# A change to a kernel

A Trainium2 kernel in raw Bass for eight cores. Each change is traced through the code before it is run; then its result is given, and at the end why.

## The inputs

From the reference program:

~~~python
D_MODEL = 1024
BATCH = 16
SEQ = 2048
DEPTH = 1
DEC_BATCH = 128
DEC_SEQ = 8
PAST_LEN = 16384
PAGE_SIZE = 128
N_HEADS = 8
QK_NOPE = 64
QK_ROPE = 32
QK_HEAD = QK_NOPE + QK_ROPE
V_HEAD = 64
Q_LORA = 384
KV_LORA = 256
ROPE_THETA = 10000.0
ATTN_SCALE = QK_HEAD ** -0.5
Q_BLOCK = 128
CONV_DIM = 512
CONV_WIDTH = 3
D_FF = int(math.ceil(8 * D_MODEL / 3 / 256)) * 256
ALPHA = (2.0 * DEPTH) ** 0.25
BETA = (8.0 * DEPTH) ** -0.25
LN_EPS = 1e-5
RMS_EPS = 1e-6
SPLITS = [Q_LORA, Q_LORA + KV_LORA, Q_LORA + KV_LORA + QK_ROPE, Q_LORA + KV_LORA + QK_ROPE + 3 * CONV_DIM]
N_IN = SPLITS[-1] + 2 * D_MODEL
def setup_inputs(seed: int = 0) -> dict:
    key = jax.random.key(seed)
    ks = jax.random.split(key, 32)
    n_pages = PAST_LEN // PAGE_SIZE
    n_pool = -(-5 * DEC_BATCH * n_pages // 4)
    L = DEPTH
    def nrm(k, shape, scale):
        return jax.random.normal(k, shape, jnp.float32) * scale
    page_table = jax.random.permutation(ks[5], n_pool)[:DEC_BATCH * n_pages].reshape(DEC_BATCH, n_pages).astype(jnp.int32)
    return {
        'x_prompt': nrm(ks[0], (BATCH, SEQ, D_MODEL), 1.0),
        'x_sample': nrm(ks[1], (DEC_BATCH, DEC_SEQ, D_MODEL), 1.0),
        'cache_kv_latent': nrm(ks[2], (L, n_pool, PAGE_SIZE, KV_LORA), 1.0),
        'cache_k_rope': nrm(ks[3], (L, n_pool, PAGE_SIZE, QK_ROPE), 1.0),
        'state_conv': nrm(ks[4], (L, DEC_BATCH, CONV_WIDTH - 1, CONV_DIM), 1.0),
        'page_table': page_table,
        'c_prompt': nrm(ks[6], (BATCH, D_MODEL), 1.0),
        'c_sample': nrm(ks[7], (DEC_BATCH, D_MODEL), 1.0),
        'w_ada': nrm(ks[8], (L, D_MODEL, 6 * D_MODEL), 0.5 * D_MODEL ** -0.5),
        'b_ada': nrm(ks[9], (L, 6 * D_MODEL), 0.01),
        'w_in': nrm(ks[10], (L, D_MODEL, N_IN), D_MODEL ** -0.5),
        'q_norm_g': 1.0 + nrm(ks[11], (L, Q_LORA), 0.01),
        'kv_norm_g': 1.0 + nrm(ks[12], (L, KV_LORA), 0.01),
        'w_uq': nrm(ks[13], (L, Q_LORA, N_HEADS * QK_HEAD), Q_LORA ** -0.5),
        'w_ukv': nrm(ks[14], (L, KV_LORA, N_HEADS, QK_NOPE + V_HEAD), KV_LORA ** -0.5),
        'w_oa': nrm(ks[15], (L, N_HEADS * V_HEAD, D_MODEL), BETA * (N_HEADS * V_HEAD) ** -0.5),
        'conv_w': nrm(ks[16], (L, CONV_WIDTH, CONV_DIM), CONV_WIDTH ** -0.5),
        'w_oc': nrm(ks[17], (L, CONV_DIM, D_MODEL), BETA * CONV_DIM ** -0.5),
        'w_o': nrm(ks[18], (L, D_MODEL, D_MODEL), BETA * D_MODEL ** -0.5),
        'ln1_g': 1.0 + nrm(ks[19], (L, D_MODEL), 0.01),
        'ln1_b': nrm(ks[20], (L, D_MODEL), 0.01),
        'w_ff1': nrm(ks[21], (L, D_MODEL, D_FF), D_MODEL ** -0.5),
        'w_ff3': nrm(ks[22], (L, D_MODEL, D_FF), D_MODEL ** -0.5),
        'w_ff2': nrm(ks[23], (L, D_FF, D_MODEL), BETA * D_FF ** -0.5),
        'ln2_g': 1.0 + nrm(ks[24], (L, D_MODEL), 0.01),
        'ln2_b': nrm(ks[25], (L, D_MODEL), 0.01),
    }
~~~

## The kernel

This version passes the check below. Parts that the changes do not touch are left out, as marked.

~~~python
import numpy as np
import ml_dtypes
from contextlib import ExitStack
import concourse.bass as bass
import concourse.mybir as mybir
from concourse.bass_utils import run_bass_kernel_spmd
F32 = mybir.dt.float32
BF16 = mybir.dt.bfloat16
I32 = mybir.dt.int32
AF = mybir.ActivationFunctionType
ALU = mybir.AluOpType
AX = mybir.AxisListType
D = 1024
# ... lines 14 to 18 left out
DFF = 2816
NIN = 4256
DEPTH = 1
ALPHA = (2.0 * DEPTH) ** 0.25
# ... lines 23 to 25 left out
PB, SB, T = 2, 16, 8
# ... lines 27 to 35 left out
TS = 4
SW = 128 * TS
NFC = DFF // 128
# ... lines 39 to 45 stand in the diff
    NST = SEQ // SW
    NS = PB * NST
    NTS = SEQ // 128
# ... lines 49 to 56 left out
    def dtmp(name, shape, dt):
        return nc.dram_tensor(name, list(shape), dt, kind="Internal").ap()
    xp = din("xp", [PB * SEQ, D]); xs = din("xs", [128, D])
# ... lines 60 to 63 left out
    wd = {n: din(n, [a, b]) for n, a, b in WNAMES}
    bada_d = din("b_ada", [1, 6 * D]); badaf_d = din("b_adaf", [128, 16])
    qg_d = din("q_norm_g", [1, QL]); kvg_d = din("kv_norm_g", [1, KVL]); convw_d = din("conv_w", [128, 4, 3])
    lnd = [din(n, [1, D]) for n in ("ln1_g", "ln1_b", "ln2_g", "ln2_b")]
    ropep_d = din("ropep", [128, NTS, 2, QKR]); ropes_d = din("ropes", [128, 2, QKR])
    ident_d = din("ident", [128, 128], BF16); maskc_d = din("maskc", [128, 128], BF16); maskt_d = din("maskt", [128, 128], BF16)
    mnew_d = din("mnew", [128, 240], BF16); ones_d = din("ones", [2, NH * SEQ], BF16)
    yp = dout("yp", [PB * SEQ, D]); ys = dout("ys", [128, D])
    latp = dout("latp", [PB * SEQ, KVL]); krp = dout("krp", [PB * SEQ, QKR]); convp = dout("convp", [PB, 128, 4, 2])
# ... lines 73 to 80 stand in the diff
        off = mark["at"]
        n = 1
        for s in shape[1:]:
            n *= s
        mark["at"] = off + (n * (2 if dt == BF16 else 4) + 31) // 32 * 32
        assert mark["at"] <= nc.sbuf_usable_end, (name, mark["at"])
        return nc.alloc_sbuf_tensor_at("sb_" + name, list(shape), dt, offset=off)
    def sem(name):
        return es.enter_context(nc.semaphore(name))
    ident = sb("ident", [128, 128], BF16); epsr = sb("epsr", [128, 1]); epsl = sb("epsl", [128, 1])
    bst = sb("bst", [128, 2, 6]); mv = sb("mv", [128, TS, 2]); lsd = sb("lsd", [128, TS]); lrs = sb("lrs", [128, TS]); nmr = sb("nmr", [128, TS])
    bst2 = sb("bst2", [128, 2, 6]); mv2 = sb("mv2", [128, TS, 2]); lsd2 = sb("lsd2", [128, TS]); lrs2 = sb("lrs2", [128, TS]); nmr2 = sb("nmr2", [128, TS])
# ... lines 93 to 108 left out
    c_end = mark["at"]
# ... lines 110 to 123 left out
    kv_begin = mark["at"]
    w_kv = sb("w_kv", [128, 2, NH * 128], BF16)
    w1_begin = mark["at"]
    mark["at"] = p_begin
    oTs = sb("oTs", [128, 4, 128], BF16)
# ... lines 129 to 168 left out
    PTb = [sb(f"PTb{i}", [128, 2 * SW], BF16) for i in range(3)]; O = sb("O", [128, TS, NH * VH], BF16); oT = sb("oT", [128, 4, SW], BF16)
    att_end = mark["at"]
# ... lines 171 to 203 stand in the diff
    bank_out = [sem(f"bank_out{i}") for i in range(8)]
    ps_full = sem("ps_full")
# ... lines 206 to 210 left out
    def bank(*k):
        b = bank_of[k]
        return pair[b // 2][:, (b % 2) * 512:(b % 2) * 512 + 512] if b < 6 else one[b - 6][:, :]
    def bank_bf(*k):
        return bank(*k).bitcast(BF16)
    def dbl(*k):
        return pair[bank_of[k] // 2][:, :]
    def dbl_bf(*k):
        return pair[bank_of[k] // 2][:, :].bitcast(BF16)
    def full(*k):
        return ps_full, filled_at[k]
    def freed(*k):
        return bank_out[bank_of[k]], freed_at[k]
# ... lines 224 to 226 left out
    hs_rdy, h_rdy, hT_st = sem("hs_rdy"), sem("h_rdy"), sem("hT_st")
    sq_rdy, sd_rdy, rinv_rdy, nb_rdy, ckv_rdy, lat_st = (sem(n) for n in ("sq_rdy", "sd_rdy", "rinv_rdy", "nb_rdy", "ckv_rdy", "lat_st"))
    krt_rdy, krb_rdy, kr_st = sem("krt_rdy"), sem("krb_rdy"), sem("kr_st")
    qnope_rdy, qr_rdy = sem("qnope_rdy"), sem("qr_rdy")
    cg_rdy, cb_st, cvo_st, us_ld, us_rdy, cvo_rdy = (sem(n) for n in ("cg_rdy", "cb_st", "cvo_st", "us_ld", "us_rdy", "cvo_rdy"))
    k_st, v_st, q_st, q_ld = sem("k_st"), sem("v_st"), sem("q_st"), [sem("q_ld0"), sem("q_ld1")]; k_ld = [sem(f"k_ld{i}") for i in range(NH)]; v_ld = [sem(f"v_ld{i}") for i in range(NH)]
    kv_ones, qrz_zero, qrz_act, qrz_dve, eps_rdy = sem("kv_ones"), sem("qrz_zero"), sem("qrz_act"), sem("qrz_dve"), sem("eps_rdy")
    nm_rdy, pv_done, o_rdy, oT_st = sem("nm_rdy"), sem("pv_done"), sem("o_rdy"), sem("oT_st")
# ... lines 235 to 247 stand in the diff
        return TS if p else 1
    def tile0(p):
# ... lines 250 to 252 left out
    def tiles_a(a):
        return TS if a < NS else 1
# ... lines 255 to 268 left out
    order = [b * NST + q for b in range(PB) for q in range(NST, 0, -1)]
# ... lines 270 to 297 left out
        for _ in steps:
# ... lines 299 to 303 left out
    def group_a(a):
        return a // NST if a < NS else PB
# ... lines 306 to 312 stand in the diff
    def parts_at(k):
        i = place[heads[blks[k][0]][0]]
        if i == 0:
            return []
        a, k0, k1 = MERGES[i - 1], step0[i] + 4, step0[i + 1]
# ... lines 318 to 327 stand in the diff
            if k[0] in SMALL:
                b = small[small_at[0] % len(small)]
# ... lines 330 to 354 left out
        def mm(o, lhs, rhs, KC):
            for kc in range(KC):
                m = h.matmul(o, lhs(kc), rhs(kc), start=kc == 0, stop=kc == KC - 1)
            return m
# ... lines 359 to 616 left out
        def merge(a, mc, part):
# ... lines 618 to 627 left out
            if mc == 0:
                if a == NS:
                    h.wait_ge(oT_ld, 16)
                else:
                    h.wait_ge(*freed("oT", a + 1))
# ... lines 633 to 635 left out
        def h2_transposes(n):
            h.wait_ge(h2_rdy, n + 1)
# ... lines 638 to 668 stand in the diff
            for t in range(tiles_a(a)):
                o = open2("f2", a, t)
                for c in range(2):
# ... lines 672 to 679 stand in the diff
        o = open1("af")
        for mc in range(16):
# ... lines 682 to 684 left out
        for kc in range(2):
# ... lines 686 to 690 left out
        for _ in proj(0):
# ... lines 692 to 721 left out
        for mc in range(8):
            for part in range(3):
# ... lines 724 to 735 stand in the diff
    def act_program(h):
        past, n_up = [], {}
        def up(ins, s):
            ins.then_inc(s, 1)
            n_up[s] = n_up.get(s, 0) + 1
            past.append((s, n_up[s]))
        def out(ins, *k):
            ins.then_inc(freed(*k)[0], 1)
            past.append(freed(*k))
        def after(n=2):
            if len(past) >= n:
                h.wait_ge(*past[-n])
# ... lines 748 to 873 left out
        def merge(a, mc, part):
            if part == 2:
                return
            n = 128 * tiles_a(a)
            h.wait_ge(*full("g", a, mc, part))
            if m_no(a, mc) > 1:
                h.wait_ge(m_rdy, m_no(a, mc) - 1)
            after()
            out(h.activation(out=TG[:, part, 0:n], in_=bank("g", a, mc, part)[:, 0:n], func=AF.Tanh, scale=0.5), "g", a, mc, part)
        def sample_weights(i):
# ... lines 884 to 890 left out
            src = dbl("s", i) if k else bank("s", i)
# ... lines 892 to 904 left out
        up(h.activation(out=cTs[:], in_=cTf[:], func=AF.Silu), c_silu)
        for _ in proj(0):
# ... lines 907 to 912 left out
        for kc in range(8):
# ... lines 914 to 924 left out
        def deviation(n):
            h.wait_ge(mv_rdy, n + 1)
            after()
            t = n % TS
            up(h.activation(out=lsd[:, t:t + 1], in_=mv[:, t, 1:2], func=AF.Sqrt, bias=epsl[:, 0:1], scale=1.0), lsd_rdy)
        def normalise(n):
# ... lines 931 to 958 stand in the diff
                if c == 1 and a:
                    h.wait_ge(mv2_rdy, a)
                    after()
                    up(h.activation(out=lsd2[:, 0:nt], in_=mv2[:, 0:nt, 1], func=AF.Sqrt, bias=epsl[:, 0:1], scale=1.0), lsd2_rdy)
                if a <= NS:
                    n = 128 * tiles_a(a)
                    h.wait_ge(*full("ff", a, c))
                    if c >= 2:
                        h.wait_ge(*freed("ff", a, c - 2))
                    elif a:
# ... lines 969 to 981 stand in the diff
            ins.then_inc(s, 1)
            n_up[s] = n_up.get(s, 0) + 1
            past.append((s, n_up[s]))
        def out(ins, *k):
            ins.then_inc(freed(*k)[0], 1)
            past.append(freed(*k))
        def after(n=2):
            if len(past) >= n:
                h.wait_ge(*past[-n])
        def mul(o, a, b):
            return h.tensor_tensor(out=o, in0=a, in1=b, op=ALU.mult)
        def add(o, a, b):
            return h.tensor_tensor(out=o, in0=a, in1=b, op=ALU.add)
        def copy(o, a):
            return h.tensor_copy(out=o, in_=a)
# ... lines 997 to 1196 left out
        def merge(a, mc, part):
            if part < 2:
                return
            n = 128 * tiles_a(a)
            c = m_no(a, mc) - 1
            h.wait_ge(*freed("g", a, mc, 0))
            h.wait_ge(*freed("g", a, mc, 1))
            h.wait_ge(*full("yy", a, mc))
            after(1)
            out(h.scalar_tensor_tensor(out=TG[:, :, 0:n], in0=TG[:, :, 0:n], scalar=1.0, in1=dbl("yy", a, mc).rearrange("p (g k) -> p g k", k=512)[:, :, 0:n],
                                       op0=ALU.add, op1=ALU.mult), "yy", a, mc)
            if c >= 2:
                h.wait_ge(mT_st[c % 2], 16 * (c // 2))
            after(1)
            up(add(mTc[c % 2][:, 0:n], TG[:, 0, 0:n], TG[:, 1, 0:n]), m_rdy)
# ... lines 1212 to 1288 left out
        up(h.tensor_scalar_add(out=adaF[:, 8:16, :], in0=adaF[:, 8:16, :], scalar1=1.0), adaf_rdy)
        for kc in range(2):
# ... lines 1291 to 1294 left out
        for kc in range(8):
# ... lines 1296 to 1302 left out
        for _ in proj(0):
# ... lines 1304 to 1308 left out
        for kc in range(2):
# ... lines 1310 to 1312 left out
        for half in range(2):
            h.wait_ge(bada_ld, 32 * (half + 1))
            for v in range(3):
                for c in range(2):
# ... lines 1317 to 1321 left out
                    src = dbl("at", half, v, c)
                    if half == 1 and c == 0:
                        out(h.scalar_tensor_tensor(out=adst[k % 2][:], in0=src, scalar=1.0, in1=badat[c][:], op0=ALU.add, op1=ALU.add), "at", half, v, c)
# ... lines 1325 to 1335 left out
                    sample_max(i + 1)
                sample_values(i)
# ... lines 1338 to 1361 stand in the diff
            after()
# ... lines 1363 to 1382 stand in the diff
                if a <= NS:
                    n = 128 * tiles_a(a)
                    h.wait_ge(silu_rdy, NFC * a + c + 1)
# ... lines 1386 to 1425 stand in the diff
        h.memset(epsl[:], LN_EPS).then_inc(eps_rdy, 1)
        h.wait_ge(eps_rdy, 2)
        h.memset(gkbc[:, KVL:LAT], 1.0).then_inc(eps_rdy, 1)
        for kc in range(8):
            h.dma_start(out=wada[:, kc, :], in_=wd["w_ada"][kc * 128:(kc + 1) * 128, 0:2 * D]).then_inc(wada_ld, 16)
        for kc in range(8):
            h.dma_start(out=w_in1[:, kc, :], in_=wd["w_in"][kc * 128:(kc + 1) * 128, 0:GATE0]).then_inc(w1_ld, 16)
        for kc in range(3):
            h.dma_start(out=w_uq[:, kc, :], in_=wd["w_uq"][kc * 128:(kc + 1) * 128, :]).then_inc(w1_ld, 16)
        for kc in range(2):
# ... lines 1436 to 1439 left out
        for half in range(2):
            h.wait_ge(*(full("at", 0, 2, 1) if half else full("af")))
            for kc in range(8):
                h.dma_start(out=wada[:, kc, :], in_=wd["w_ada"][kc * 128:(kc + 1) * 128, (half + 1) * 2 * D:(half + 2) * 2 * D]).then_inc(wada_ld, 16)
# ... lines 1444 to 1447 left out
        weights = [(w_g, kc, wd["w_in"][kc * 128:(kc + 1) * 128, GATE0:NIN]) for kc in range(8)]
        weights += [(w, kc, wd[n][kc * 128:(kc + 1) * 128, :]) for w, n in ((w_oa, "w_oa"), (w_oc, "w_oc")) for kc in range(4)]
# ... lines 1450 to 1455 stand in the diff
            if n >= n_first and weights:
                if n == n_first:
                    h.wait_ge(*freed("qb", NS, TS - 1))
                    h.wait_ge(*freed("b", NS, 3))
                    h.wait_ge(cb_st, 16 * (NS + 1))
                    h.wait_ge(k_st, 16 * 9 * NS)
                    h.wait_ge(v_st, 16 * NS)
                    h.wait_ge(q_st, 16 * NS)
# ... lines 1464 to 1469 stand in the diff
                    h.wait_ge(*full("pv", unit_of_page((m - NXB) // 2)))
                h.indirect_dma_start(out=Xb[m % NXB][:, :], out_offset=None, in_=pool_d[g][:, :],
# ... lines 1472 to 1477 stand in the diff
        h.wait_ge(o_rdy, NS * NH)
        h.wait_ge(*full("oT", order[-1]))
# ... lines 1480 to 1490 stand in the diff
            if s is pool_step:
                n_step[0] += 1
                h.wait_ge(pool_step, n_step[0])
        h.wait_ge(ln1_ld, 32)
        for n in range(NROW):
            a, t = rows_of(n)
            if t == 0 and (a == 0 or group_a(a) != group_a(a - 1)):
                h.wait_ge(ada_ld, 32 * (group_a(a) + 1))
                step(h.tensor_tensor(out=ptmp[:], in0=G2[:], in1=ln1[:, 1, :], op=ALU.mult))
                step(h.tensor_tensor(out=B2[:], in0=B2[:], in1=ptmp[:], op=ALU.add))
                step(h.tensor_tensor(out=G2[:], in0=G2[:], in1=ln1[:, 0, :], op=ALU.mult))
# ... lines 1502 to 1524 stand in the diff
                     (gkbc[:, 0:KVL], kvg_d.partition_broadcast(128)), (convw[:], convw_d), (ropep[:], ropep_d), (ropes[:], ropes_d), (badaf[:], badaf_d), (ptT[0:NPG, :], pt_d)):
            h.dma_start(out=o, in_=i).then_inc(const_ld, 16)
        def x_load(p):
            for kc in range(8):
# ... lines 1529 to 1531 left out
                if p:
                    src = xpT[kc * 128:(kc + 1) * 128, (p - 1) * SW:p * SW]
                else:
                    src = xsT[kc * 128:(kc + 1) * 128, :]
# ... lines 1536 to 1600 left out
        def merge_store(a, mc):
            n = 128 * tiles_a(a)
            c = m_no(a, mc) - 1
            h.wait_ge(m_rdy, c + 1)
            h.dma_start(out=mT_d[a, :, mc, 0:n], in_=mTc[c % 2][:, 0:n]).then_inc(mT_st[c % 2], 16)
# ... lines 1606 to 1631 left out
        for a, mc, part in parts_at(len(blks) - 1):
            if part == 2:
                merge_done(a, mc)
        def x_rows(t_, a, t):
            return t_[a * SW + t * 128:a * SW + (t + 1) * 128, :]
        def gate_row_load(g):
            h.dma_start(out=g1bc[:], in_=ada_d[g, :, 0:D]).then_inc(g1_ld, 16)
        def rows_load(g):
            for o, c in ((B2, 1), (G2, 2)):
                h.dma_start(out=o[:], in_=ada_d[g, :, c * D:(c + 1) * D]).then_inc(ada_ld, 16)
        def out_load(a):
# ... lines 1643 to 1665 stand in the diff
        gate_row_load(0)
        rows_load(0)
# ... lines 1668 to 1734 stand in the diff
            pe_program(h)
        @block.scalar
        def _(h):
            act_program(h)
        @block.vector
        def _(h):
            dve_program(h)
        @block.gpsimd
        def _(h):
            pool_program(h)
        @block.sync
        def _(h):
# ... lines 1747 to 1755 left out
def run(inputs, SEQ, NPG, NPOOL, PAST):
# ... lines 1757 to 1770 left out
    mc = np.where(np.arange(128)[None, :] <= np.arange(128)[:, None], 0.0, NEG).astype(np.float32)
# ... lines 1772 to 1784 left out
    xp = f(inputs["x_prompt"]); xs = f(inputs["x_sample"]); ptab = f(inputs["page_table"]).astype(np.int32)
# ... lines 1786 to 1797 left out
    R = res.results
# ... lines 1799 to 1807 left out
    SEQ = inputs["x_prompt"].shape[1]
# ... lines 1809 to 1811 left out
~~~

## The check

Each version is built for the chip and then run in the instruction-level simulator with its race detector on. The run must end, and the outputs must be finite and agree with the reference within bounds. A version can fail by a data race, a semaphore race, a deadlock, NaN or inf, wrong values, a read of memory that it has not written, or a refusal by the build. The simulator fills memory that was never written with NaN and refuses most reads of bytes that still belong to an earlier tile. The race detector takes semaphore waits and drains, with what follows from them, as order. Queue order serves between TensorE's matmuls and transposes, except in the row-tile case below; on another engine it does not order a compute instruction's write after an earlier compute instruction's read, whatever the distance. It also counts as data races, when nothing orders them, two engines on one PSUM bank and 32-partition quadrant, reads included; two matmuls from different row tiles of one tiling mode into one bank and quadrant; and two Pool instructions in which different Q7 cores both read or both write the same 16 partitions, the cores being counted from each operand's start partition. A wait on an engine's compute instruction covers its earlier compute instructions. Most reads of SBUF or PSUM bytes last written under another tensor's name are refused, padding included.

## Change 1, to the kernel above

~~~diff
--- before.py
+++ after.py
@@ -39,7 +39,9 @@
 NFG = NFC // 2
 NXB = 6
 NXR = 3
-LAG = 4
+NR = 8
+NH2 = 3
+NWR = 3
 WNAMES = (("w_ada", D, 6 * D), ("w_in", D, NIN), ("w_uq", QL, NH * QKH), ("w_ukv", KVL, NH * 128), ("w_oa", NH * VH, D),
           ("w_oc", CD, D), ("w_o", D, D), ("w_ff1", D, DFF), ("w_ff3", D, DFF), ("w_ff2", DFF, D))
 def build(SEQ, NPG, NPOOL):
@@ -73,8 +75,8 @@
     lats = dout("lats", [128, KVL]); krs = dout("krs", [128, QKR]); convs = dout("convs", [128, 4, SB, 2])
     hT_d = dtmp("hT_d", [NS + 1, 128, 8, SW], BF16); oT_d = dtmp("oT_d", [128, 4, 128], BF16); mT_d = dtmp("mT_d", [NS + 1, 128, 8, SW], BF16)
     qT_d = dtmp("qT_d", [NS, QKH, NH, SW], BF16); K_d = dtmp("K_d", [PB, QKH, NH, SEQ], BF16); V_d = dtmp("V_d", [PB, 128, NH, NTS * (VH + 1)], BF16)
-    cbT_d = dtmp("cbT_d", [NS + 1, 128, 4, SW], BF16); h2T_d = dtmp("h2T_d", [NS + 1, 128, 8, SW], BF16)
-    x1_d = dtmp("x1_d", [PB * SEQ + 128, D], F32); ada_d = dtmp("ada_d", [3, 128, 4 * D], F32)
+    cbT_d = dtmp("cbT_d", [NS + 1, 128, 4, SW], BF16)
+    w13_d = dtmp("w13_d", [NFG, 128, 2, 8, 256], BF16); ada_d = dtmp("ada_d", [3, 128, 4 * D], F32)
     base = (nc.sbuf_base + 191) // 64 * 64
     mark = {"at": base}
     def sb(name, shape, dt=F32):
@@ -171,33 +173,39 @@
     w_g = sb("w_g", [128, 8, 2 * D], BF16); w_oa = sb("w_oa", [128, 4, D], BF16); w_oc = sb("w_oc", [128, 4, D], BF16)
     TG = sb("TG", [128, 2, SW])
     mark["at"] = c_end
-    w_o = sb("w_o", [128, 8, D], BF16); mT = [sb(f"mT{i}", [128, 8, SW], BF16) for i in range(2)]
-    R = [sb(f"R{i}", [128, D]) for i in range(TS)]; tmp = sb("tmp", [128, D]); ptmp = sb("ptmp", [128, D])
-    assert mark["at"] <= kv_begin
+    w_o = sb("w_o", [128, 8, D], BF16)
+    mT = sb("mT", [128, 8, SW], BF16)
+    r_begin = mark["at"]
+    R = [sb(f"R{i}", [128, D]) for i in range(NR)]; ptmp = sb("ptmp", [128, D])
+    assert mark["at"] <= kv_begin - 1024
+    mark["at"] = kv_begin
+    ln2 = [sb("ln2g", [128, D])]
+    assert mark["at"] <= w1_begin
     mark["at"] = w1_begin
-    g1bc = sb("g1bc", [128, D]); G2 = sb("G2", [128, D]); B2 = sb("B2", [128, D]); ln1 = sb("ln1", [128, 2, D])
-    h2 = [sb(f"h2_{i}", [128, D], BF16) for i in range(2)]; h2T = [sb(f"h2T{i}", [128, 8, 128], BF16) for i in range(2)]
-    row_end = mark["at"]
-    NEARLY, NMID = 5, 10
-    w_f = {}
-    def ff_group(g):
-        for n in ("f1", "f3"):
-            w_f[n, g] = sb(f"w_{n}_{g}", [128, 8, 256], BF16)
+    tmp = sb("tmp", [128, D]); h2 = [sb(f"h2_{i}", [128, D], BF16) for i in range(NH2)]
+    g1bc = sb("g1bc", [128, D]); g_begin = mark["at"]; G2 = sb("G2", [128, D]); B2 = sb("B2", [128, D]); ln1 = sb("ln1", [128, 2, D])
+    h2Tb = sb("h2Tb", [128, 8, SW], BF16); w_fs = [sb(f"w_fs{i}", [128, 2, 8, 256], BF16) for i in range(NWR)]; SIL = [sb(f"SIL{i}", [128, SW]) for i in range(2)]
+    assert mark["at"] <= att_end - 8192
+    ln2 += [sb("ln2b", [128, D])]
+    aT = []
+    def more_aT(end):
+        while len(aT) < NFC and mark["at"] + 2 * SW <= end:
+            aT.append(sb(f"aT{len(aT)}", [128, SW], BF16))
+    more_aT(att_end)
+    mark["at"] = att_end
+    w_f2 = sb("w_f2", [128, NFC, D], BF16); g2bc = sb("g2bc", [128, D])
+    more_aT(nc.sbuf_usable_end)
     mark["at"] = b_begin
-    h2Tb = sb("h2Tb", [128, 8, SW], BF16); SIL = [sb(f"SIL{i}", [128, SW]) for i in range(2)]
-    w_f2 = sb("w_f2", [128, NFC, D], BF16)
-    RB = [sb(f"RB{i}", [128, D]) for i in range(TS)]; tmpB = sb("tmpB", [128, D])
-    ln2 = [sb("ln2g", [128, D]), sb("ln2b", [128, D])]; ln1b = [sb("ln1g", [128, D]), sb("ln1b", [128, D])]; g2bc = sb("g2bc", [128, D])
-    for g in range(NMID, NFG):
-        ff_group(g)
-    assert mark["at"] >= row_end
-    for g in range(NEARLY):
-        ff_group(g)
-    assert mark["at"] <= att_end - 8192
-    ff_group(NEARLY)
-    aT = sb("aT", [128, NFC, SW], BF16)
-    for g in range(NEARLY + 1, NMID):
-        ff_group(g)
+    more_aT(c_end)
+    assert len(aT) == NFC
+    mark["at"] = c_end
+    w_fo = [sb(f"w_fo{i}", [128, 2, 8, 256], BF16) for i in range(2)]
+    w_fm = sb("w_fm", [128, 2, 8, 256], BF16)
+    mark["at"] = r_begin + 4 * D
+    w_fr = sb("w_fr", [128, 2, 8, 256], BF16)
+    mark["at"] = g_begin
+    w_fg = sb("w_fg", [128, 2, 8, 256], BF16)
+    w_slot = w_fs + w_fo + [w_fm, w_fr, w_fg]
     pair = [es.enter_context(nc.psum_tensor(f"ps_pair{i}", [128, 1024], F32)) for i in range(3)]
     one = [es.enter_context(nc.psum_tensor(f"ps_one{i}", [128, 512], F32)) for i in range(2)]
     acc = one[1]
@@ -235,13 +243,13 @@
     xb_ld = [sem(f"xb_ld{i}") for i in range(NXB)]
     s_negm, s_corr, s_ol = sem("s_negm"), sem("s_corr"), sem("s_ol")
     wg_ld, wk_ld, v_ones, wo_ld, ln1_ld, ada_ld = (sem(n) for n in ("wg_ld", "wk_ld", "v_ones", "wo_ld", "ln1_ld", "ada_ld"))
-    hc_ld, oT_ld, mT_st, mT_ld = sem("hc_ld"), sem("oT_ld"), [sem("mT_st0"), sem("mT_st1")], [sem("mT_ld0"), sem("mT_ld1")]
-    m_rdy, mv_rdy, lsd_rdy, nmr_rdy, xh_rdy = (sem(n) for n in ("m_rdy", "mv_rdy", "lsd_rdy", "nmr_rdy", "xh_rdy")); x1_st = [sem(f"x1_st{t}") for t in range(TS)]
-    h2_rdy, h2T_st, pool_step = sem("h2_rdy"), [sem("h2T_st0"), sem("h2T_st1")], sem("pool_step")
-    fw_ld = [sem(f"fw_ld{g}") for g in range(NFG)]; f2_ld = sem("f2_ld")
-    hb_ld, g2_ld, ln2_ld, ln1b_ld, g1_ld = sem("hb_ld"), sem("g2_ld"), sem("ln2_ld"), sem("ln1b_ld"), sem("g1_ld")
+    hc_ld, oT_ld, mT_st, mT_ld = sem("hc_ld"), sem("oT_ld"), [sem("mT_st0"), sem("mT_st1")], sem("mT_ld")
+    m_rdy, mv_rdy, lsd_rdy, nmr_rdy, xh_rdy = (sem(n) for n in ("m_rdy", "mv_rdy", "lsd_rdy", "nmr_rdy", "xh_rdy"))
+    h2_rdy, pool_step, gb_rdy = sem("h2_rdy"), sem("pool_step"), sem("gb_rdy")
+    w13_st = sem("w13_st"); fw_ld = [sem(f"fw_ld{i}") for i in range(len(w_slot))]; f2_ld = sem("f2_ld")
+    g2_ld, ln2_ld, g1_ld = sem("g2_ld"), sem("ln2_ld"), sem("g1_ld")
     silu_rdy, mv2_rdy, lsd2_rdy, nmr2_rdy, xh2_rdy, y_rdy = (sem(n) for n in ("silu_rdy", "mv2_rdy", "lsd2_rdy", "nmr2_rdy", "xh2_rdy", "y_rdy"))
-    y_st = [sem(f"y_st{t}") for t in range(TS)]; xr_ld = [sem(f"xr_ld{t}") for t in range(TS)]; xb2_ld = [sem(f"xb2_ld{t}") for t in range(TS)]
+    y_st = [sem(f"y_st{i}") for i in range(NR)]; xr_ld = [sem(f"xr_ld{i}") for i in range(NR)]
     dve_step, act_step = sem("dve_step"), sem("act_step")
     NCONST = 11
     def tiles(p):
@@ -306,7 +314,6 @@
     NROW = NS * TS + 1
     MERGES = [p - 1 for p in order] + [NS]
     LAST = MERGES[NS - 1]
-    H2_LATE = {1 + 2 * i: NROW - LAG + i for i in range(LAG)}
     step0 = [blk_no[i * NH, 0] for i in range(NS)] + [len(blks)]
     def m_no(a, mc):
         return 8 * MERGES.index(a) + mc + 1
@@ -318,10 +325,21 @@
         if k < k0:
             return []
         return [(a, i // 3, i % 3) for i in range(24 * (k - k0) // (k1 - k0), 24 * (k + 1 - k0) // (k1 - k0))]
-    def parts_after_row(n):
-        return [(NS, n, i) for i in range(3)] if n < 8 else []
     def rows_of(n):
         return n // TS, n % TS
+    def row_at(a, c):
+        t = (c - 10) // 3
+        return (a + 1) * TS + t if c >= 10 and c % 3 == 1 and t < TS and (a + 1) * TS + t < NROW else None
+    def turned_after(a, t):
+        return [n for n in ((a + 1) * TS + i for i in ((0, 1), (2,), (3,), ())[t]) if n < NROW]
+    def w_use(a, g):
+        if a < NS or g < 3:
+            k = NFG * a + g
+            return k % NWR, k // NWR + 1
+        if g < 7 or g == NFG - 1:
+            return NWR + min(g - 3, 4), 1
+        k = NFG * a + g - 4
+        return k % NWR, k // NWR + 1
     SMALL = ("krT", "qb", "mr", "xr", "pt", "pv", "ol", "h2T")
     def pe_program(h):
         def open1(*k):
@@ -638,31 +656,32 @@
             open1("h2T", n)
             o = bank_bf("h2T", n)
             for j in range(8):
-                m = h.transpose(o[:, j * 128:(j + 1) * 128], h2[n % 2][:, j * 128:(j + 1) * 128], ident[:])
+                m = h.transpose(o[:, j * 128:(j + 1) * 128], h2[n % NH2][:, j * 128:(j + 1) * 128], ident[:])
             filled(m)
         def out_row(n):
             a, t = rows_of(n)
             if n == 0:
                 h.wait_ge(wo_ld, 16 * 8)
             if t == 0:
-                h.wait_ge(mT_ld[a % 2], 16 * (a // 2 + 1))
+                h.wait_ge(mT_ld, 16 * (a + 1))
             o = open2("wo", n)
             for c in range(2):
-                m = mm(o[:, c * 512:(c + 1) * 512], lambda kc: mT[a % 2][:, kc, t * 128:(t + 1) * 128], lambda kc: w_o[:, kc, c * 512:(c + 1) * 512], 8)
+                m = mm(o[:, c * 512:(c + 1) * 512], lambda kc: mT[:, kc, t * 128:(t + 1) * 128], lambda kc: w_o[:, kc, c * 512:(c + 1) * 512], 8)
             filled(m)
         def ffn_up(a):
             n = 128 * tiles_a(a)
-            h.wait_ge(hb_ld, 16 * (a + 1))
+            for t in range(tiles_a(a)):
+                h.wait_ge(*freed("h2T", a * TS + t))
             for c in range(NFC):
-                if a == 0 and c % 2 == 0:
-                    h.wait_ge(fw_ld[c // 2], 32)
+                i, v = w_use(a, c // 2)
+                if c % 2 == 0:
+                    h.wait_ge(fw_ld[i], 16 * v)
                 o = open2("ff", a, c)
-                for i, w in enumerate(("f1", "f3")):
-                    wt = w_f[w, c // 2]
-                    m = mm(o[:, i * 512:i * 512 + n], lambda kc: wt[:, kc, (c % 2) * 128:(c % 2) * 128 + 128], lambda kc: h2Tb[:, kc, 0:n], 8)
+                for f in range(2):
+                    m = mm(o[:, f * 512:f * 512 + n], lambda kc: w_slot[i][:, f, kc, (c % 2) * 128:(c % 2) * 128 + 128], lambda kc: h2Tb[:, kc, 0:n], 8)
                 filled(m)
-                if a == 0 and c in H2_LATE:
-                    h2_transposes(H2_LATE[c])
+                if row_at(a, c) is not None:
+                    out_row(row_at(a, c))
         def ffn_down(a):
             if a == 0:
                 h.wait_ge(f2_ld, 16 * 11)
@@ -672,8 +691,10 @@
                     for k in range(NFC):
                         if t == 0 and c == 0:
                             h.wait_ge(*freed("ff", a, k))
-                        m = h.matmul(o[:, c * 512:(c + 1) * 512], aT[:, k, t * 128:(t + 1) * 128], w_f2[:, k, c * 512:(c + 1) * 512], start=k == 0, stop=k == NFC - 1)
+                        m = h.matmul(o[:, c * 512:(c + 1) * 512], aT[k][:, t * 128:(t + 1) * 128], w_f2[:, k, c * 512:(c + 1) * 512], start=k == 0, stop=k == NFC - 1)
                 filled(m)
+                for n in turned_after(a, t):
+                    h2_transposes(n)
         h.wait_ge(const_ld, 16 * NCONST)
         h.wait_ge(c_silu, 1)
         h.wait_ge(wada_ld, 16 * 8)
@@ -724,12 +745,13 @@
                 merge(LAST, mc, part)
             if mc == 0:
                 sample_out()
-        for n in range(NROW):
-            out_row(n)
-            for part in parts_after_row(n):
-                merge(*part)
-            if n >= LAG:
-                h2_transposes(n - LAG)
+            if mc >= 4:
+                out_row(mc - 4)
+        for t in range(TS):
+            for mc in (2 * t, 2 * t + 1):
+                for part in range(3):
+                    merge(NS, mc, part)
+            h2_transposes(t)
         for a in range(NS + 1):
             ffn_up(a)
             ffn_down(a)
@@ -931,28 +953,31 @@
             t = n % TS
             h.wait_ge(nmr_rdy, n + 1)
             after()
-            up(h.activation(out=R[t][:], in_=R[t][:], func=AF.Identity, scale=lrs[:, t:t + 1], bias=nmr[:, t:t + 1]), xh_rdy)
+            up(h.activation(out=R[n % NR][:], in_=R[n % NR][:], func=AF.Identity, scale=lrs[:, t:t + 1], bias=nmr[:, t:t + 1]), xh_rdy)
         def h2_out(n):
+            t = n % TS
             h.wait_ge(*full("h2T", n))
-            if n >= 2:
-                h.wait_ge(h2T_st[n % 2], 16 * (n // 2))
-            after()
-            out(h.copy(out=h2T[n % 2][:].rearrange("p k q -> p (k q)"), in_=bank_bf("h2T", n)), "h2T", n)
+            after()
+            out(h.copy(out=h2Tb[:, :, t * 128:(t + 1) * 128], in_=bank_bf("h2T", n).rearrange("p (k q) -> p k q", q=128)), "h2T", n)
+        def normalise2(a, t):
+            h.wait_ge(nmr2_rdy, a + 1)
+            after()
+            r = R[(a * TS + t) % NR]
+            up(h.activation(out=r[:], in_=r[:], func=AF.Identity, scale=lrs2[:, t:t + 1], bias=nmr2[:, t:t + 1]), xh2_rdy)
         for mc in range(8):
             for part in range(3):
                 merge(LAST, mc, part)
-        for n in range(NROW):
-            for part in parts_after_row(n):
-                merge(*part)
-            deviation(n)
-            if n >= 1:
-                normalise(n - 1)
-            if n >= LAG:
-                h2_out(n - LAG)
-        def normalise2(a, t):
-            h.wait_ge(nmr2_rdy, a + 1)
-            after()
-            up(h.activation(out=RB[t][:], in_=RB[t][:], func=AF.Identity, scale=lrs2[:, t:t + 1], bias=nmr2[:, t:t + 1]), xh2_rdy)
+            if mc > 4:
+                normalise(mc - 5)
+            if mc >= 4:
+                deviation(mc - 4)
+        for t in range(TS):
+            for mc in (2 * t, 2 * t + 1):
+                for part in range(3):
+                    merge(NS, mc, part)
+            if t == 0:
+                normalise(TS - 1)
+            h2_out(t)
         for a in range(NS + 2):
             nt = tiles_a(a - 1) if a else 0
             for c in range(NFC):
@@ -969,13 +994,16 @@
                         h.wait_ge(*freed("ff", a - 1, NFC - 2 + c))
                     after()
                     up(h.activation(out=SIL[c % 2][:, 0:n], in_=dbl("ff", a, c)[:, 0:n], func=AF.Silu), silu_rdy)
-                    if a == 0:
-                        if c == 0:
-                            normalise(NROW - 1)
-                        if c in H2_LATE:
-                            h2_out(H2_LATE[c])
-                if c % 2 == 1 and 3 <= c < 3 + 2 * nt:
-                    normalise2(a - 1, (c - 3) // 2)
+                if c % 2 == 0 and 2 <= c < 2 + 2 * nt:
+                    normalise2(a - 1, (c - 2) // 2)
+                if c >= 1 and row_at(a, c - 1) is not None:
+                    deviation(row_at(a, c - 1))
+                if c >= 2 and row_at(a, c - 2) is not None:
+                    normalise(row_at(a, c - 2))
+            if a <= NS:
+                for t in range(tiles_a(a)):
+                    for n in turned_after(a, t):
+                        h2_out(n)
     def dve_program(h):
         past, n_up = [], {}
         def up(ins, s=dve_step):
@@ -1338,24 +1366,24 @@
         sample_max(0)
         weave((y for p in range(1, NS + 1) for y in proj(p)), third, 0, H_PROJ, Y_PROJ)
         weave(attention(), third, H_PROJ, N_THIRD, Y_ATT)
-        for mc in range(8):
-            for part in range(3):
-                merge(LAST, mc, part)
-            if mc == 0:
-                h.wait_ge(*full("of"))
-                after()
-                out(copy(oTs[:, :, :], bank("of").rearrange("p (c q) -> p c q", q=128)), "of")
         def stats(r, b, m, s):
             for i in range(2):
                 after(1 if i == 0 else 2)
                 up(h.bn_stats(out=b[:, i, :], in_=r[:, i * 512:(i + 1) * 512]))
             after(1)
             up(h.bn_aggr(out=m, in_=b[:].rearrange("p a b -> p (a b)")), s)
-        def scale_and_shift(nt, m, sd_, rs, nm_, s):
-            after()
-            up(h.reciprocal(out=rs[:, 0:nt], in_=sd_[:, 0:nt]))
+        def row_in(n):
+            a, t = rows_of(n)
+            r = R[n % NR]
+            h.wait_ge(*full("wo", n))
+            if t == 0:
+                h.wait_ge(g1_ld, 16 * (group_a(a) + 1))
+            h.wait_ge(xr_ld[n % NR], 16 * (n // NR + 1))
             after(1)
-            up(h.scalar_tensor_tensor(out=nm_[:, 0:nt], in0=m[:, 0:nt, 0], scalar=-1.0, in1=rs[:, 0:nt], op0=ALU.mult, op1=ALU.mult), s)
+            out(h.scalar_tensor_tensor(out=tmp[:], in0=dbl("wo", n), scalar=0.5, in1=g1bc[:], op0=ALU.mult, op1=ALU.mult), "wo", n)
+            after(1)
+            up(h.scalar_tensor_tensor(out=r[:], in0=r[:], scalar=ALPHA, in1=tmp[:], op0=ALU.mult, op1=ALU.add))
+            stats(r, bst, mv[:, t, :], mv_rdy)
         def row_scale(n):
             t = n % TS
             h.wait_ge(lsd_rdy, n + 1)
@@ -1363,20 +1391,47 @@
             up(h.reciprocal(out=lrs[:, t:t + 1], in_=lsd[:, t:t + 1]))
             after(1)
             up(h.scalar_tensor_tensor(out=nmr[:, t:t + 1], in0=mv[:, t, 0:1], scalar=-1.0, in1=lrs[:, t:t + 1], op0=ALU.mult, op1=ALU.mult), nmr_rdy)
-        for n in range(NROW):
-            a, t = rows_of(n)
-            h.wait_ge(*full("wo", n))
-            if t == 0:
-                h.wait_ge(g1_ld, 16 * (group_a(a) + 1))
-            h.wait_ge(xr_ld[t], 16 * (a + 1))
+        def residual(n):
+            r = R[n % NR]
+            h.wait_ge(h2_rdy, n + 1)
+            for g, f in ((0, mul), (1, add)):
+                after(1)
+                up(f(r[:], r[:], ln1[:, g, :]))
+        def final_scale(a):
+            nt = tiles_a(a)
+            h.wait_ge(lsd2_rdy, a + 1)
+            after()
+            up(h.reciprocal(out=lrs2[:, 0:nt], in_=lsd2[:, 0:nt]))
             after(1)
-            out(h.scalar_tensor_tensor(out=tmp[:], in0=dbl("wo", n), scalar=0.5, in1=g1bc[:], op0=ALU.mult, op1=ALU.mult), "wo", n)
+            up(h.scalar_tensor_tensor(out=nmr2[:, 0:nt], in0=mv2[:, 0:nt, 0], scalar=-1.0, in1=lrs2[:, 0:nt], op0=ALU.mult, op1=ALU.mult), nmr2_rdy)
+        def final(n):
+            r = R[n % NR]
+            h.wait_ge(xh2_rdy, n + 1)
+            if n == 0:
+                h.wait_ge(ln2_ld, 32)
+            after()
+            up(mul(r[:], r[:], ln2[0][:]))
             after(1)
-            up(h.scalar_tensor_tensor(out=R[t][:], in0=R[t][:], scalar=ALPHA, in1=tmp[:], op0=ALU.mult, op1=ALU.add))
-            stats(R[t], bst, mv[:, t, :], mv_rdy)
-            for part in parts_after_row(n):
-                merge(*part)
-            row_scale(n)
+            up(add(r[:], r[:], ln2[1][:]), y_rdy)
+        for mc in range(8):
+            for part in range(3):
+                merge(LAST, mc, part)
+            if mc == 0:
+                h.wait_ge(*full("of"))
+                after()
+                out(copy(oTs[:, :, :], bank("of").rearrange("p (c q) -> p c q", q=128)), "of")
+            if mc > 4:
+                row_scale(mc - 5)
+            if mc >= 4:
+                row_in(mc - 4)
+        for t in range(TS):
+            for mc in (2 * t, 2 * t + 1):
+                for part in range(3):
+                    merge(NS, mc, part)
+                if mc == 0:
+                    row_scale(TS - 1)
+        for i in range(2):
+            h.wait_ge(mT_st[i], 16 * (m_no(NS, 7) // 2))
         for a in range(NS + 2):
             nprev = tiles_a(a - 1) if a else 0
             for c in range(NFC):
@@ -1386,40 +1441,28 @@
                     if a and c == 0:
                         h.wait_ge(*full("f2", a - 1, nprev - 1))
                     after()
-                    out(mul(aT[:, c, 0:n], SIL[c % 2][:, 0:n], dbl("ff", a, c)[:, 512:512 + n]), "ff", a, c)
-                    if a == 0 and c in (9, 11):
-                        g = ln1b[(c - 9) // 2]
-                        h.wait_ge(ln1b_ld, 32)
-                        after(1)
-                        up(h.tensor_scalar(out=g[:], in0=g[:], scalar1=ALPHA, scalar2=None, op0=ALU.mult))
-                    if c >= 12 and c % 2 == 0 and (c - 12) // 2 < tiles_a(a):
-                        t = (c - 12) // 2
-                        h.wait_ge(xb2_ld[t], 16 * (a + 1))
-                        after(1)
-                        up(mul(RB[t][:], RB[t][:], ln1b[0][:]))
-                        after(1)
-                        up(add(RB[t][:], RB[t][:], ln1b[1][:]))
+                    out(mul(aT[c][:, 0:n], SIL[c % 2][:, 0:n], dbl("ff", a, c)[:, 512:512 + n]), "ff", a, c)
                 if a and c == 1:
-                    h.wait_ge(lsd2_rdy, a)
-                    scale_and_shift(nprev, mv2, lsd2, lrs2, nmr2, nmr2_rdy)
-                if c % 2 == 1 and 5 <= c < 5 + 2 * nprev:
-                    t = (c - 5) // 2
-                    h.wait_ge(xh2_rdy, (a - 1) * TS + t + 1)
-                    h.wait_ge(ln2_ld, 32)
-                    after()
-                    up(mul(RB[t][:], RB[t][:], ln2[0][:]))
-                    after(1)
-                    up(add(RB[t][:], RB[t][:], ln2[1][:]), y_rdy)
+                    final_scale(a - 1)
+                if c % 2 == 1 and 3 <= c < 3 + 2 * nprev:
+                    final((a - 1) * TS + (c - 3) // 2)
+                if a <= NS and c % 2 == 0 and 2 <= c < 2 + 2 * tiles_a(a):
+                    residual(a * TS + (c - 2) // 2)
+                if c >= 1 and row_at(a, c - 1) is not None:
+                    row_in(row_at(a, c - 1))
+                if c >= 2 and row_at(a, c - 2) is not None:
+                    row_scale(row_at(a, c - 2))
             if a <= NS:
                 for t in range(tiles_a(a)):
+                    r = R[(a * TS + t) % NR]
                     h.wait_ge(*full("f2", a, t))
                     if t == 0:
                         h.wait_ge(g2_ld, 16 * (group_a(a) + 1))
                     after(1)
-                    out(mul(tmpB[:], dbl("f2", a, t), g2bc[:]), "f2", a, t)
+                    out(mul(tmp[:], dbl("f2", a, t), g2bc[:]), "f2", a, t)
                     after(1)
-                    up(add(RB[t][:], RB[t][:], tmpB[:]))
-                    stats(RB[t], bst2, mv2[:, t, :], mv2_rdy if t == tiles_a(a) - 1 else dve_step)
+                    up(h.scalar_tensor_tensor(out=r[:], in0=r[:], scalar=ALPHA, in1=tmp[:], op0=ALU.mult, op1=ALU.add))
+                    stats(r, bst2, mv2[:, t, :], mv2_rdy if t == tiles_a(a) - 1 else dve_step)
     def pool_program(h):
         h.memset(epsr[:], RMS_EPS).then_inc(eps_rdy, 1)
         h.wait_ge(eps_rdy, 1)
@@ -1450,6 +1493,11 @@
         def weight_load():
             w, kc, src = weights.pop(0)
             h.dma_start(out=w[:, kc, :], in_=src).then_inc(wg_ld, 16)
+        casts = [(g, i) for g in range(NFG) for i in range(2)]
+        def cast():
+            g, i = casts.pop(0)
+            src = wd["w_ff3" if i else "w_ff1"]
+            h.dma_start(out=w13_d[g, :, i], in_=src.rearrange("(k p) n -> p k n", p=128)[:, :, g * 256:(g + 1) * 256]).then_inc(w13_st, 16)
         n_first = page_unit(H_PROJ // 3) + 3
         for n in range(NPU):
             pr, g = n // NU, n % NU
@@ -1464,6 +1512,8 @@
                     h.wait_ge(cvo_st, 16 * (PB + 1))
                 weight_load()
                 weight_load()
+            elif n >= n_first and casts:
+                cast()
             for a in range(2):
                 m = 2 * n + a
                 if m >= NXB:
@@ -1472,6 +1522,8 @@
                                      in_offset=bass.IndirectOffsetOnAxis(ap=ptT[0:NPG, 2 * pr + a:2 * pr + a + 1], axis=0)).then_inc(xb_ld[m % NXB], 16)
         while weights:
             weight_load()
+        while casts:
+            cast()
         h.wait_ge(*full("pv", unit_of_page(NPU - 3)))
         for kc in range(2):
             h.dma_start(out=w_kv2[:, kc, :], in_=wd["w_ukv"][kc * 128:(kc + 1) * 128, :]).then_inc(wk_ld, 16)
@@ -1480,11 +1532,6 @@
         h.wait_ge(*freed("of"))
         for kc in range(8):
             h.dma_start(out=w_o[:, kc, :], in_=wd["w_o"][kc * 128:(kc + 1) * 128, :]).then_inc(wo_ld, 16)
-        def ff_load(g):
-            for n in ("f1", "f3"):
-                h.dma_start(out=w_f[n, g][:], in_=wd["w_f" + n].rearrange("(k p) n -> p k n", p=128)[:, :, g * 256:(g + 1) * 256]).then_inc(fw_ld[g], 16)
-        for g in range(NEARLY):
-            ff_load(g)
         n_step = [0]
         def step(ins, s=pool_step):
             ins.then_inc(s, 1)
@@ -1502,23 +1549,14 @@
             h.wait_ge(xh_rdy, n + 1)
             if n:
                 h.wait_ge(h2_rdy, n)
-            step(h.tensor_tensor(out=ptmp[:], in0=R[t][:], in1=G2[:], op=ALU.mult))
-            if n >= 2:
-                h.wait_ge(*full("h2T", n - 2))
-            step(h.tensor_tensor(out=h2[n % 2][:], in0=ptmp[:], in1=B2[:], op=ALU.add), h2_rdy)
-            if n == 8:
+            step(h.tensor_tensor(out=ptmp[:], in0=R[n % NR][:], in1=G2[:], op=ALU.mult))
+            if n >= NH2:
+                h.wait_ge(*full("h2T", n - NH2))
+            step(h.tensor_tensor(out=h2[n % NH2][:], in0=ptmp[:], in1=B2[:], op=ALU.add), h2_rdy)
+            if n == TS - 1:
                 h.wait_ge(*full("yy", NS, 7))
-                for g in range(NEARLY, NMID):
-                    ff_load(g)
-        h.wait_ge(*full("h2T", NROW - 1))
-        for t in range(TS):
-            h.wait_ge(x1_st[t], 16 * ((NROW - t + TS - 1) // TS))
-        h.wait_ge(h2T_st[0], 16 * ((NROW + 1) // 2))
-        h.wait_ge(h2T_st[1], 16 * (NROW // 2))
-        for g in range(NMID, NFG):
-            ff_load(g)
-        for k in range(11):
-            h.dma_start(out=w_f2[:, 2 * k:2 * k + 2, :], in_=wd["w_ff2"].rearrange("(k p) n -> p k n", p=128)[:, 2 * k:2 * k + 2, :]).then_inc(f2_ld, 16)
+                for k in range(11):
+                    h.dma_start(out=w_f2[:, 2 * k:2 * k + 2, :], in_=wd["w_ff2"].rearrange("(k p) n -> p k n", p=128)[:, 2 * k:2 * k + 2, :]).then_inc(f2_ld, 16)
     def sp_program(h):
         h.dma_start(out=cTf[:], in_=cT_d).then_inc(c_ld, 16)
         for o, i in ((ident[:], ident_d), (maskc[:], maskc_d), (maskt[:], maskt_d), (mnew[:], mnew_d), (qgbc[:], qg_d.partition_broadcast(128)),
@@ -1643,23 +1681,19 @@
             n = 128 * tiles_a(a)
             for c in range(m_no(a, 6) - 1, m_no(a, 7)):
                 h.wait_ge(mT_st[c % 2], 16 * (c // 2 + 1))
-            if a >= 2:
-                h.wait_ge(*full("wo", (a - 2) * TS + TS - 1))
-            h.dma_start(out=mT[a % 2][:, :, 0:n], in_=mT_d[a, :, :, 0:n]).then_inc(mT_ld[a % 2], 16)
+            if a:
+                h.wait_ge(*full("wo", a * TS - 1))
+            h.dma_start(out=mT[:, :, 0:n], in_=mT_d[a, :, :, 0:n]).then_inc(mT_ld, 16)
         def row_load(n):
             a, t = rows_of(n)
-            if a:
-                h.wait_ge(h2_rdy, n - TS + 1)
-                h.wait_ge(x1_st[t], 16 * a)
-            h.dma_start(out=R[t][:], in_=x_rows(xp, a, t) if a < NS else xs).then_inc(xr_ld[t], 16)
-        def x1_store(n):
+            h.dma_start(out=R[n % NR][:], in_=x_rows(xp, a, t) if a < NS else xs).then_inc(xr_ld[n % NR], 16)
+        def y_store(n):
             a, t = rows_of(n)
-            h.wait_ge(xh_rdy, n + 1)
-            h.dma_start(out=x_rows(x1_d, a, t), in_=R[t][:]).then_inc(x1_st[t], 16)
-        def h2T_store(n):
-            a, t = rows_of(n)
-            h.wait_ge(*freed("h2T", n))
-            h.dma_start(out=h2T_d[a, :, :, t * 128:(t + 1) * 128], in_=h2T[n % 2][:]).then_inc(h2T_st[n % 2], 16)
+            h.wait_ge(y_rdy, n + 1)
+            h.dma_start(out=x_rows(yp, a, t) if a < NS else ys, in_=R[n % NR][:]).then_inc(y_st[n % NR], 16)
+        def w_load(a, g):
+            i, v = w_use(a, g)
+            h.dma_start(out=w_slot[i][:], in_=w13_d[g]).then_inc(fw_ld[i], 16)
         h.wait_ge(o_rdy, NS * NH)
         for i in range(2):
             h.dma_start(out=ln1[:, i, :], in_=lnd[i].partition_broadcast(128)).then_inc(ln1_ld, 16)
@@ -1668,67 +1702,64 @@
         merge_store(LAST, 0)
         h.wait_ge(*freed("of"))
         h.dma_start(out=oT_d, in_=oTs[:]).then_inc(oT_st, 16)
+        out_load(0)
+        h.wait_ge(oT_st, 16)
         for n in range(TS):
             row_load(n)
-        out_load(0)
-        out_load(1)
         for mc in range(1, 8):
             merge_store(LAST, mc)
         merge_load(NS)
-        for n in range(NROW + LAG):
-            a, t = rows_of(n)
-            if n < NROW:
-                for b, mc, part in parts_after_row(n):
-                    if part == 2:
-                        merge_store(b, mc)
-                if t == TS - 1 and a + 2 <= NS:
-                    out_load(a + 2)
-                if t == TS - 1 and group_a(a + 1) != group_a(a):
-                    h.wait_ge(mv_rdy, n + 1)
-                    gate_row_load(group_a(a + 1))
-            if 0 < n <= NROW:
-                x1_store(n - 1)
-            if n >= LAG:
-                h2T_store(n - LAG)
-            m = n - 2
-            if 0 <= m < NROW:
-                if m + TS < NROW:
-                    row_load(m + TS)
-                if m % TS == TS - 1 and group_a(m // TS + 1) != group_a(m // TS):
-                    h.wait_ge(h2_rdy, m + 1)
-                    rows_load(group_a(m // TS + 1))
-            if n == NROW - 1:
-                h.wait_ge(*full("yy", NS, 7))
-                h.dma_start(out=h2Tb[:], in_=h2T_d[0]).then_inc(hb_ld, 16)
-        for t in range(TS):
-            h.wait_ge(x1_st[t], 16 * ((NROW - t + TS - 1) // TS))
-        h.wait_ge(h2T_st[0], 16 * ((NROW + 1) // 2))
-        h.wait_ge(h2T_st[1], 16 * (NROW // 2))
-        for i in range(2):
-            h.dma_start(out=ln1b[i][:], in_=lnd[i].partition_broadcast(128)).then_inc(ln1b_ld, 16)
+        h.wait_ge(w13_st, 16 * 2 * NFG)
+        for g in range(NWR):
+            w_load(0, g)
+        for mc in range(8):
+            merge_store(NS, mc)
+        for n in range(TS, NR):
+            row_load(n)
+        out_load(1)
+        h.dma_start(out=g2bc[:], in_=ada_d[0, :, 3 * D:4 * D]).then_inc(g2_ld, 16)
         for i in range(2):
             h.dma_start(out=ln2[i][:], in_=lnd[2 + i].partition_broadcast(128)).then_inc(ln2_ld, 16)
         for a in range(NS + 2):
-            if a <= NS:
-                n = 128 * tiles_a(a)
-                if a:
-                    h.wait_ge(*full("ff", a - 1, NFC - 1))
-                    h.dma_start(out=h2Tb[:, :, 0:n], in_=h2T_d[a, :, :, 0:n]).then_inc(hb_ld, 16)
-            for t in range(TS):
-                if a and t < tiles_a(a - 1):
-                    h.wait_ge(y_rdy, (a - 1) * TS + t + 1)
-                    h.dma_start(out=x_rows(yp, a - 1, t) if a - 1 < NS else ys, in_=RB[t][:]).then_inc(y_st[t], 16)
-                if a <= NS and t < tiles_a(a):
-                    if a:
-                        h.wait_ge(y_st[t], 16 * a)
-                    h.dma_start(out=RB[t][:], in_=x_rows(x1_d, a, t)).then_inc(xb2_ld[t], 16)
-            if a <= NS and (a == 0 or group_a(a) != group_a(a - 1)):
-                if a:
+            nprev = tiles_a(a - 1) if a else 0
+            new = 0 < a <= NS and group_a(a) != group_a(a - 1)
+            for c in range(NFC):
+                if new and c == 1:
                     h.wait_ge(mv2_rdy, a)
-                h.dma_start(out=g2bc[:], in_=ada_d[group_a(a), :, 3 * D:4 * D]).then_inc(g2_ld, 16)
-        h.wait_ge(y_st[0], 16 * (NS + 1))
-        for t in range(1, TS):
-            h.wait_ge(y_st[t], 16 * NS)
+                    h.dma_start(out=g2bc[:], in_=ada_d[group_a(a), :, 3 * D:4 * D]).then_inc(g2_ld, 16)
+                g = c // 2 + NWR
+                if c % 2 and a < NS:
+                    h.wait_ge(*full("ff", a, c))
+                    w_load(a + g // NFG, g % NFG)
+                if c % 2 and a == NS and g + 4 < NFG - 1:
+                    h.wait_ge(*full("ff", a, c))
+                    w_load(a, g + 4)
+                if c % 2 == 1 and 3 <= c < 3 + 2 * nprev:
+                    n = (a - 1) * TS + (c - 3) // 2
+                    y_store(n)
+                if c % 2 == 0 and 4 <= c < 4 + 2 * nprev:
+                    n = (a - 1) * TS + (c - 4) // 2
+                    if n + NR < NROW:
+                        h.wait_ge(y_st[n % NR], 16 * (n // NR + 1))
+                        row_load(n + NR)
+            if a + 2 <= NS:
+                out_load(a + 2)
+                if group_a(a + 2) != group_a(a + 1):
+                    h.wait_ge(mv_rdy, (a + 2) * TS)
+                    gate_row_load(group_a(a + 2))
+                    h.wait_ge(h2_rdy, (a + 2) * TS)
+                    rows_load(group_a(a + 2))
+            if a == NS - 1:
+                h.wait_ge(*full("wo", NROW - 1))
+                for g in (3, 4, 5):
+                    w_load(NS, g)
+                for n in ((NS - 2) * TS + 1, (NS - 2) * TS + 2):
+                    h.wait_ge(y_st[n % NR], 16 * (n // NR + 1))
+                w_load(NS, 6)
+                h.wait_ge(h2_rdy, NROW)
+                w_load(NS, NFG - 1)
+        for i in range(NR):
+            h.wait_ge(y_st[i], 16 * ((NROW - i + NR - 1) // NR))
     with nc.Block() as block:
         @block.tensor
         def _(h):
~~~

### Trace

1. The hunks, in order.
- Constants: `LAG` goes; `NR = 8`, `NH2 = 3`, `NWR = 3` come.
- DRAM: `h2T_d`, `x1_d` go; `w13_d` [11,128,2,8,256] bf16 comes.
- SBUF: `mT` single, `R` 8 rows; `tmp`, `h2`, `h2Tb`, `w_fs`, `SIL` at `w1_begin`; `ln2g` at `kv_begin`; `w_f2`, `g2bc` at `att_end`; 22 tiles `aT` in gaps; `w_fo`, `w_fm`, `w_fr`, `w_fg` overlay `w_o`, `mT`, R[1..2], G2/B2.
- Semaphores: `fw_ld` per slot, `w13_st`, one `mT_ld`, `xr_ld` and `y_st` per R slot; x1, h2T and hb ones go.
- Helpers `row_at`, `turned_after`, `w_use`.
- Pool: `cast()`, h2 ring of 3, w_f2 loads at row 3.
- SP: row, weight and y traffic in one loop.

2. Sizes. With SEQ 2048, NST = 4, NS = 8, NROW = 33, MERGES = 3,2,1,0,7,6,5,4,8, LAST = 4. From `c_end`: w_o 16 KiB, mT 8, R 32, ptmp 4, 60 in all against 56 before. From `w1_begin`: 4+6+4+4+4+8+8+24+4 = 66 KiB, then ln2b 4. `ln2g` needs 4096 bytes and `w_kv` before it is 2·1024·2 = 4096, so that assert holds with equality. `w_f2` 44 + `g2bc` 4 lie past `att_end`. Whether `assert len(aT) == NFC` holds needs `b_begin`, `c_end` and the usable end, which are left out. The total cannot be formed exactly; the old layout used nearly the same memory, so it is tight.

3. Overlays. w_fo is 2·8 = 16 KiB = w_o; w_fm 8 = mT; `r_begin + 4 * D` is R[1], and 8 KiB covers R[1], R[2]; w_fg at `g_begin` covers G2 and B2, not ln1. Is R[1] or R[2] needed late? Row 32 sits in R[0], rows 28..31 in R[4..7], and `for n in ((NS - 2) * TS + 1, (NS - 2) * TS + 2)` waits on y_st for rows 25 and 26 (value 64, four stores). w_fo and w_fm follow `full("wo", NROW - 1)`. w_fg follows `h2_rdy >= 33`, the last Pool read of G2/B2. Closed.

4. Weight ring. For a < 8, k = 11a+g. SP after ff(a,c) with c odd loads group c//2+3, so load k+3 follows the last read of k. a=7, c=17,19,21 load (8,0),(8,1),(8,2): k = 88,89,90. At a=8, c=1,3,5 load (8,7),(8,8),(8,9): k = 91,92,93, slots 1,2,0, v = 31,31,32. Slot 1 then holds loads 1,4,…,88,91, which is 31. The PE waits `16 * v`. Each slot has one DMA in flight, since the PE waited for its predecessor before the `full` that releases it. Groups 3..6 use slots 3..6 and group 10 slot 7, v = 1. Closed.

5. Casts. `w13_d[g, :, i]` is [128,8,256], as is the source view. The transfer is issued from the Pool queue, where the Trainium skill's DMA page places casting transfers. 22 casts give 352, and SP waits `16 * 2 * NFG` = 352 before any read. Does Pool reach the casts without needing the sample merge that SP issues later? `while casts` precedes the wk_ld loads and asks nothing of SP's later lines. Closed.

6. First rows. PE `out_row(0)` after merge(LAST,4) needs wo_ld (Pool, after `freed("of")`, given by DVE at mc = 0) and mT_ld 16. `out_load(0)` needs mT_st for c = 30, 31, long done. DVE mc=4 does row_in(0), ACT mc=4 deviation(0), DVE mc=5 row_scale(0), ACT mc=5 normalise(0) before deviation(1). Row 3: deviation at mc=7; DVE row_scale(3) after merge(NS,0); ACT normalise(3) after merge(NS,1). ACT merge(NS,1) needs m_rdy 65 only, which DVE gives. No cycle.

7. h2 for rows 0..3. Pool row 3 needs `full("h2T", 0)`, which PE gives after merges NS 0 and 1. Only then does Pool wait for `full("yy", NS, 7)`; PE needs h2_rdy 1..3 before it, all earlier. The w_f2 loads thus follow the last merge matmul.

8. Steady rows. `row_at`: c = 10,13,16,19 give rows 4(a+1)+0..3. PE: ff10, wo, ff11, ff12, ff13; with three pairs rotating, ff13 may need wo freed, and DVE does that after mul(11). ACT c=11 does silu(11) then deviation; DVE mul(11), row_in. At c=12, DVE row_scale, ACT normalise. The last is c=21, inside NFC = 22. a=7 has only row 32; a=8 none.

9. Transposes: after f2 t=0 rows 4(a+1) and +1, then +2, then +3. Row 7's h2 needs full h2T(4), issued at t=0; PE asks for row 7 at t=2. Is h2Tb overwritten while ffn_up(a) reads it? h2_out waits full h2T, a later PE instruction than every ffn_up(a) matmul. ffn_up(a+1) waits `freed("h2T", ...)` for all its rows. Closed.

10. mT single: out_load(a) waits full wo(4a−1). out_load(8) runs at SP a=6, its row in ffn_up(7). At a=2 SP waits h2_rdy 16: Pool row 15 needs h2T(12), from ffn_down(2), which needs no later SP line. The same holds at a=6 (32) and a=7 (33).

11. R life. row_in, ACT normalise, Pool read, residual at DVE c=2,4,6,8 after `h2_rdy`; Pool waited ln1_ld, so ln1 is ordered too. Then f2 with ALPHA, stats, normalise2 at ACT c=2.., final at DVE c=3.., y_store at SP c=3.., row_load(n+8) at c=4... Row 16 loads at a=3 c=4 and is read at c=11. final_scale at c=1 gets lsd2 from ACT c=1, before silu(1). No cycle. Final counts: y_st[0] 80, the others 64, matching 5 and 4 stores.

12. Small tiles. lrs and nmr slot t is rewritten for row n+4 after lsd_rdy n+5; ACT's deviation(n+4) lies behind normalise(n), so the wait covers it. mv slot: row_scale(n) had waited lsd_rdy. `tmp` is used by DVE alone, each with `after(1)`.

13. aT over TG or mTc: `after()` alone would leave the last add of merge(NS,7), which reads TG, uncovered before the first aT write. That closes both the add and the DMA reads. aT reuse in later a is held by `full("f2", a - 1, nprev - 1)`.

14. g2bc, g1bc: reloads at a=4 and 8 wait mv2_rdy a; gate rows wait mv_rdy 16 and 32. ln2 and R[4..7] load after merge_store(NS,7), beyond all merge reads. The w_fs area lies below `att_end - 8192`, as the earlier early weight groups did, and its loads follow m_rdy of LAST's last merge and `freed("of")`. No conflict shows on the printed lines; other tenants are left out.

15. Weighing: no fault found. The riskiest access is the first aT write over TG/mTc, closed by the mT_st waits; next the w_fr overlay, closed by y_st of rows 25 and 26. What remains is the space assert and left-out tenants of the overlays. The forecast is a pass.

Verdict before the run: it passes the check (chance of passing: 80 in 100).

### Result

The version passed the check. It also gave the right result on a Trainium2 chip.

## Why change 1 passed

A near version failed with a data race:

~~~text
RaceCondition: Single-core race (core 0)
WRITE(sb_w_f1_191) without proper synchronization with prior op WRITE(sb_w_f1_191) that updates fw_ld1 to 496, but this WRITE only waited on fw_ld1 >= 480. Both are SDMA packets (numbered per (queue, engine) ring, over the whole run, in the order their producers registered them): prior is packets on HWDGE queue of SP (qSPDynamicHW) engines 0,1,2,3,4,5,6,7,8,9,10,11,12,13,14,15 (#542 on engine 0); current is packets on HWDGE queue of SP (qSPDynamicHW) engines 0,1,2,3,4,5,6,7,8,9,10,11,12,13,14,15 (#547 on engine 0): same ring (engine 0), but no packet from #542 up to (not including) #547 carrie [cut]
[cut]
~~~

From that version to this one:

~~~diff
--- before.py
+++ after.py
@@ -184,6 +184,6 @@
     mark["at"] = w1_begin
     tmp = sb("tmp", [128, D]); h2 = [sb(f"h2_{i}", [128, D], BF16) for i in range(NH2)]
-    g1bc = sb("g1bc", [128, D]); G2 = sb("G2", [128, D]); B2 = sb("B2", [128, D]); ln1 = sb("ln1", [128, 2, D])
-    h2Tb = sb("h2Tb", [128, 8, SW], BF16); w_f = [sb(f"w_f{i}", [128, 2, 8, 256], BF16) for i in range(NWR)]; SIL = [sb(f"SIL{i}", [128, SW]) for i in range(2)]
+    g1bc = sb("g1bc", [128, D]); g_begin = mark["at"]; G2 = sb("G2", [128, D]); B2 = sb("B2", [128, D]); ln1 = sb("ln1", [128, 2, D])
+    h2Tb = sb("h2Tb", [128, 8, SW], BF16); w_fs = [sb(f"w_fs{i}", [128, 2, 8, 256], BF16) for i in range(NWR)]; SIL = [sb(f"SIL{i}", [128, SW]) for i in range(2)]
     assert mark["at"] <= att_end - 8192
     ln2 += [sb("ln2b", [128, D])]
@@ -204,5 +204,7 @@
     mark["at"] = r_begin + 4 * D
     w_fr = sb("w_fr", [128, 2, 8, 256], BF16)
-    w_slot = w_f + w_fo + [w_fm, w_fr]
+    mark["at"] = g_begin
+    w_fg = sb("w_fg", [128, 2, 8, 256], BF16)
+    w_slot = w_fs + w_fo + [w_fm, w_fr, w_fg]
     pair = [es.enter_context(nc.psum_tensor(f"ps_pair{i}", [128, 1024], F32)) for i in range(3)]
     one = [es.enter_context(nc.psum_tensor(f"ps_one{i}", [128, 512], F32)) for i in range(2)]
@@ -335,6 +337,6 @@
             k = NFG * a + g
             return k % NWR, k // NWR + 1
-        if g < 7:
-            return NWR + g - 3, 1
+        if g < 7 or g == NFG - 1:
+            return NWR + min(g - 3, 4), 1
         k = NFG * a + g - 4
         return k % NWR, k // NWR + 1
@@ -1730,5 +1732,5 @@
                     h.wait_ge(*full("ff", a, c))
                     w_load(a + g // NFG, g % NFG)
-                if c % 2 and a == NS and g + 4 < NFG:
+                if c % 2 and a == NS and g + 4 < NFG - 1:
                     h.wait_ge(*full("ff", a, c))
                     w_load(a, g + 4)
@@ -1755,4 +1757,6 @@
                     h.wait_ge(y_st[n % NR], 16 * (n // NR + 1))
                 w_load(NS, 6)
+                h.wait_ge(h2_rdy, NROW)
+                w_load(NS, NFG - 1)
         for i in range(NR):
             h.wait_ge(y_st[i], 16 * ((NROW - i + NR - 1) // NR))
~~~

The change could most easily have broken in the last stage, a = 8, where groups 3 to 6 leave the three-slot ring. Group 7 (k = 91, slot 1) is loaded once `full("ff", 8, 1)` is met. The tensor engine first waits for it at c = 14.

In the near version group 10 has k = 94, also slot 1, and its load waits only for `full("ff", 8, 7)`. By then the tensor engine has waited on slot 1 only for k = 88, which is 16·30 = 480. The load for k = 91 brings `fw_ld1` to 496. The message gives exactly these numbers: prior update to 496, waited `>= 480`, both writes to slot 1's buffer, both packets on SP's queue. Group 10 could also replace group 7 before it is read; that damage was not run.

The deciding rule, from the DMA skill page and the message, is that one queue does not order two DMA writes; a completion wait does.

This version sends group 10 to slot 7 through `if g < 7 or g == NFG - 1:` and stops the ring at `g + 4 < NFG - 1`. Its buffer `w_fg` lies over G2 and B2, and `h.wait_ge(h2_rdy, NROW)` puts the load after Pool's last read of both. The last ring loads, groups 7 to 9, replace groups 0 to 2, already read.

The trace in hindsight. The forecast was right. Step 4 decided it: it counted k = 91, 92, 93 into slots 1, 2, 0 with v = 31, 31, 32, put group 10 in slot 7, and tied each release to a wait on the previous load. Step 3 closed the new overlay with `h2_rdy >= 33`. The recounts hold, among them 352, 16·36 and y_st of 80 and 64. Step 4 did not say why group 10 is kept out of the ring. Step 2's space question and step 14's other tenants rested on left-out lines, and step 2's likeness to the old layout was a guess; the pass settles the build's asserts and shows no conflict in the simulator.

To carry over. When some uses in a ring of DMA-loaded buffers move to separate slots, recount for each remaining load which use last held its slot, and check that the released step has waited for and read that one.
